# A change to a kernel

A Trainium2 kernel in raw Bass. Each change is traced through the code before it is run; then its result is given, and at the end why.

## The inputs

From the reference program:

~~~python
D_MODEL = 1024
BATCH = 1
SEQ = 256
DEPTH = 2
CTX_LEN = 256
GRID_W = 64
N_MOD = 9
D_FF = 2816
NORM_EPS = 1e-6
RWKV_HEAD = 64
D_RWKV = 3 * D_MODEL // 4
RWKV_HEADS = D_RWKV // RWKV_HEAD
DECAY_RANK = 64
ICLR_RANK = 64
GATE_RANK = 128
DECAY_SCALE = 0.606531
GN_EPS = 64e-5
D_FOURIER = D_MODEL // 4
FOURIER_GROUPS = 4
FOURIER_GROUP = D_FOURIER // FOURIER_GROUPS
D_A_IN = 3 * D_RWKV + DECAY_RANK + ICLR_RANK + GATE_RANK
D_EVEN_IN = D_A_IN + D_FOURIER
D_MIX_EVEN = D_RWKV + D_FOURIER
D_CONV = 3 * D_MODEL // 4
CONV_WIDTH = 31
POOL_WIDTHS = (2, 4, 8, 16)
D_POOL = D_MODEL // 4
POOL_GROUP = D_POOL // len(POOL_WIDTHS)
D_ODD_IN = 2 * D_CONV + D_POOL
D_MIX_ODD = D_CONV + D_POOL
DN_ALPHA = (2.0 * DEPTH) ** 0.25
DN_BETA = (8.0 * DEPTH) ** -0.25
LN_EPS = 1e-5
RG_WIDTH = D_MODEL
RG_BLOCKS = 16
RG_BLOCK = RG_WIDTH // RG_BLOCKS
CONV_W = 4
RG_C = 8.0
GLA_HEADS = 4
GLA_DK = (D_MODEL // 2) // GLA_HEADS
GLA_DV = D_MODEL // GLA_HEADS
GLA_RANK = 16
MLA_V = 128
def setup_inputs(seed=0):
    out = dict(first_inputs(seed))
    for name, value in second_inputs(seed + 1).items():
        if name != "x":
            out[name + "_2"] = value
    return out
def setup_inputs(seed=0):
    import zlib
    import numpy as np
    out = dict(_drawn_inputs(seed))
    spreads = {}
    factors = {'ctx': 3.627,
     'c_ctx': 5.616,
     'e_k_k': 6.907,
     'e_gn_w': 6.038,
     'e_gn_b': 8.0,
     'o_conv_b': 8.0,
     'o_cnorm_g': 4.989,
     'o_pool_scale': 3.985,
     'mod_b_2': 4.684,
     'conv_b_2': 8.0,
     'rg_ba_2': 31.733,
     'rg_bx_2': 8.0,
     'gla_wa2_2': 3.402,
     'gla_ba_2': 8.0,
     'gla_norm_g_2': 8.0,
     'q_norm_g_2': 8.0,
     'kv_norm_g_2': 8.0}
    for name, (base, spread) in spreads.items():
        noise = np.random.default_rng([zlib.crc32(name.encode()), seed]).standard_normal(out[name].shape)
        drawn = base * np.exp(spread * noise) if base else spread * noise
        out[name] = __import__('jax').numpy.asarray(drawn.astype(out[name].dtype))
    for name, factor in factors.items():
        out[name] = (out[name] * factor).astype(out[name].dtype)
    return out
~~~

## The kernel

This version passes the check below. Parts that the changes do not touch are left out, as marked.

~~~python
from contextlib import ExitStack
import numpy as np
import concourse.bass as bass
from concourse import mybir
ALU = mybir.AluOpType
ACT = mybir.ActivationFunctionType
AX = mybir.AxisListType
F32 = mybir.dt.float32
I32 = mybir.dt.int32
P = 128
D = 1024
DT = D // P
S = 256
FF = 2816
FT = FF // P
PAIRS = FT // 2
NMOD = 9
MT = NMOD * D // P
PRE = 4
# ... lines 20 to 43 left out
def constant_table():
    parts, at, n = [], {}, 0
    def add(name, a):
        nonlocal n
        full = np.zeros((P, a.shape[1]), np.float32)
        full[:a.shape[0]] = a
        parts.append(full)
        at[name] = (n, a.shape[1])
        n += a.shape[1]
# ... lines 53 to 75 left out
        both = np.concatenate([pick(u) for u in up], 1)
# ... lines 77 to 93 left out
    add("eps", np.tile(np.array([[1e-6, 64e-5, 1e-5 / ALPHA ** 2, 1e-5, 1.0, 0.0, np.pi / 2]]), (P, 1)))
# ... lines 95 to 103 left out
        for of in names:
# ... lines 105 to 109 left out
        self.eng, self.sem, self.n = eng, sem, 0
# ... lines 111 to 117 left out
def build(nc, t, out, table_at, stop=None):
    stop = STOP if stop is None else stop
    with ExitStack() as ctx:
        def sb(name, shape, dt=F32):
            return ctx.enter_context(nc.sbuf_tensor(name, shape, dt))
        def sem(name):
            return ctx.enter_context(nc.semaphore(name))
# ... lines 125 to 127 left out
        X = sb("X", [P, 2, DT, S])
        Y = sb("Y", [P, DT, 2 * S])
# ... lines 130 to 140 left out
        PSF = ctx.enter_context(nc.psum_tensor("PS", [P, 8 * 512], F32))
        PS = [PSF[:, 512 * i:512 * (i + 1)] for i in range(8)]
        NORM_PS, SQ_PS = PS[5], PS[4]
# ... lines 144 to 152 left out
        SQ = Y
        PIECES = 4
# ... lines 155 to 157 left out
        def vec(name, i, n=1):
            a = VEC_AT[name] + i
            return VEC[:, a:a + n]
        ident, ones = tab("ident"), tab("ones")
        eps = {e: tab("eps")[:, k:k + 1] for k, e in enumerate(("rms", "gn", "ln", "rms2", "one", "zero", "halfpi"))}
# ... lines 163 to 168 left out
        s_pre = [sem(f"first_modulation_weights_loaded{i}") for i in range(PRE)]
# ... lines 170 to 174 left out
        s_ev = sem("dense_tile_read")
        s_silu = sem("silu_ready")
        s_sq = sem("squares_ready")
        s_ns = sem("norm_sum_done")
        s_rs = sem("root_ready")
        s_xr = sem("x_ready")
        s_y = sem("y_ready")
        s_yl = sem("y_of_first_sequence_ready")
# ... lines 183 to 188 stand in the diff
        count = {"w": 0, "t": PRE, "silu": 0, "sums": 0}
        def ffn(gu, down, T, groups, mod, k, scale):
            tiles = 2 if T == S else 4
            sec = dict(kind="ffn", gu=gu.rearrange("(k p) n -> p k n", p=P), down=down.rearrange("(k p) n -> p k n", p=P),
                       T=T, groups=groups, w0=count["w"], t0=count["t"], silu0=count["silu"], per=tiles, mod=mod, k=k,
                       scale=scale)
            sec["ends"] = [sec["t0"] + tiles * (j + 1) for j in range(PAIRS)]
            sec["ends"] += [sec["ends"][-1] + 2 * (j + 1) for j in range(4)]
            sec["t1"] = sec["ends"][-1]
            count["w"] += PAIRS + 4
            count["t"] = sec["t1"]
            count["silu"] += FT
            plan.append(sec)
            return sec
        def small_ffn(gu, down, groups, mod, k, scale):
            n_ = PAIRS + 4
            sec = dict(kind="small", gu=gu.rearrange("(k p) n -> p k n", p=P), down=down.rearrange("(k p) n -> p k n", p=P),
                       T=S, groups=groups, w0=count["w"], t0=count["t"], n0=count["sums"], i=count["sums"] // n_, mod=mod,
                       k=k, scale=scale)
            sec["fa0"] = sec["i"] * (3 * PAIRS + 4)
            sec["fd0"] = sec["i"] * (5 * PAIRS + 6 * 4)
            sec["td"] = sec["t0"] + 7 * PAIRS
            sec["ends"] = [sec["t0"] + 7 * (j + 1) for j in range(n_)]
            sec["t1"] = sec["ends"][-1]
            count["w"] += n_
            count["t"] = sec["t1"]
            count["sums"] += n_
            plan.append(sec)
            return sec
# ... lines 218 to 237 left out
        def wide(c, kt, cols=2 * P):
            return wslot(c)[:, 0:kt * cols].rearrange("p (k n) -> p k n", k=kt)
        HT = S // 2
# ... lines 241 to 265 left out
        def block_bank(b, q):
            at = HT * q if b[0] == b[1] else 0
# ... lines 268 to 307 left out
        NT, TQ, CH = 2, RT // 2, 4
# ... lines 309 to 332 left out
        def bank(t, s, g=0):
# ... lines 334 to 397 left out
        def front_at(seq, t0):
            first, middle, last = FRONT[seq]
            at, n = {}, t0
# ... lines 401 to 410 left out
        def rwkv_plan():
            w = t["e_w_in"][0].rearrange("(k p) n -> p k n", p=P)
            def front(seq):
                at, end = front_at(seq, count["t"])
# ... lines 415 to 433 left out
            def ups(sp):
                sp.wait_ge(s_acc, F[1]["group0"])
                sp.dma_start(JUNK[:, :], t["e_ups"][:, 0:D]).then_inc(s_mix, 16)
                sp.dma_start(WUP_REST, t["e_ups"][:, D:2 * RT * P]).then_inc(s_mix, 16)
# ... lines 438 to 440 left out
            def then(sp):
                sp.wait_ge(s_mm, m["pb"]["t1"])
# ... lines 443 to 448 left out
        def proj_pe(pe, mm, sec, rhs, n_y=None):
            idx = sec["t0"]
            for j, (src, tiles) in enumerate(sec["chunks"]):
                c = sec["w0"] + j
                pe.wait_ge(s_w[c % 2], 32 * (c // 2 + 1))
                kt, n_ = src.shape[1], src.shape[2]
                for q in tiles:
# ... lines 456 to 458 left out
                    for k in range(kt):
                        if n_y and idx == sec["t0"] and k % (DT // PIECES) == 0:
                            pe.wait_ge(s_y, n_y - PIECES + 1 + k // (DT // PIECES))
# ... lines 462 to 465 left out
        def rwkv_scan_pe(pe, mm, seq):
# ... lines 467 to 479 left out
            def keys(n, which):
                def at(g, f, q):
# ... lines 482 to 596 left out
        def rwkv_pe(pe, mm, ph):
            m = mixers["rwkv"]
            for seq in range(2):
                sec = m["pa" if seq == 0 else "pb"]
                at = sec["at"]
# ... lines 602 to 760 left out
        def rwkv_act(act, A, link, ph):
# ... lines 762 to 765 left out
            for seq in range(2):
                sec = m["pa" if seq == 0 else "pb"]
                at = sec["at"]
# ... lines 769 to 827 left out
        def rwkv_scan_dve(dve, V, link, seq):
# ... lines 829 to 839 left out
            def first_b(t, n):
                dve.wait_ge(s_pf[t], e_first.after(n, "B0"))
                of = flat(t, 1).rearrange("p (q d e) -> p q d e", q=TQ, d=2)
# ... lines 843 to 924 left out
        def rwkv_keys_pool(pool, seq):
            at = mixers["rwkv"]["pa" if seq == 0 else "pb"]["at"]
# ... lines 927 to 992 left out
        def rwkv_dve(dve, V, link, ph):
# ... lines 994 to 1004 left out
            for seq in range(2):
                sec = m["pa" if seq == 0 else "pb"]
                at = sec["at"]
# ... lines 1008 to 1083 left out
        def proj_add(dve, V, sec, n_xa=0):
# ... lines 1085 to 1133 left out
        def conv_phases(layer):
            m = mixers["conv"]
            sec = m["pin"]
            n_y = n["y"]
# ... lines 1138 to 1228 left out
            n_rs = bump("rs")
# ... lines 1230 to 1324 left out
        def gla_phases(layer):
            m = mixers["gla"]
            n_y, n_xa = n["y"], n["xa"]
# ... lines 1328 to 1437 left out
            def act(act, A, link):
# ... lines 1439 to 1465 left out
                for i in range(24):
# ... lines 1467 to 1498 left out
                    elif i == 18:
                        for g in range(2):
                            act.wait_ge(s_ge, G_SQ - 4 + 4 * g)
                            A(AI[:, 4 * g:4 * g + 4], AR_[:, 4 * g:4 * g + 4], ACT.Square).then_inc(s_ga, 1)
                    elif i in (19, 20):
                        g = i - 19
                        act.wait_ge(s_gm, G_SQ + g + 1)
                        A(RR[:, 2 * g:2 * g + 2], gbank(G_SQ + g)[:, :].rearrange("p (a b) -> p a b", a=2), ACT.Sqrt,
                          bias=eps["rms2"], scale=1.0 / S).then_inc(s_ga, 1)
            def dve(dve, V, link):
                def say(ins, k):
                    ins.then_inc(s_xr, 1)
                    dve.wait_ge(s_xr, k)
# ... lines 1512 to 1607 left out
        QP = region(4864, [NH, S])
# ... lines 1609 to 1628 left out
        def mla_plan():
# ... lines 1630 to 1641 left out
            def first(sp):
                sp.dma_start(POSI[:, :], t["positions_2"][0:1, :].to_broadcast([HD, S])).then_inc(s_pos, 16)
# ... lines 1644 to 1646 left out
        def mla_phases(layer):
            m = mixers["mla"]
            n_y, n_xa = n["y"], n["xa"]
# ... lines 1650 to 1656 left out
            def pe(pe, mm):
# ... lines 1658 to 1666 left out
                pe.wait_ge(s_xr, n_lat)
# ... lines 1668 to 1703 left out
                pe.wait_ge(s_xr, n_rope)
                pe.wait_ge(s_ev, idx)
                def scores(h):
                    if h == 2:
                        pe.wait_ge(s_xr, n_rest)
                    if h >= 3:
                        pe.wait_ge(s_me, 2 * (h - 2))
                    bank = PS[h % 3]
# ... lines 1712 to 1718 left out
                def turned(h):
# ... lines 1720 to 1722 left out
                    bank = PS[3 + h % 2]
# ... lines 1724 to 1727 left out
                def values(h):
# ... lines 1729 to 1731 left out
                    bank = PS[6 + h % 2]
# ... lines 1733 to 1746 left out
            def act(act, A, link):
# ... lines 1748 to 1757 left out
                A(SQM, CQ, ACT.Square).then_inc(s_ma, 1)
# ... lines 1759 to 1763 left out
                for i in range(16):
                    act.wait_ge(s_mm, idx + 1)
                    if i < 8:
                        A(QN[:, i], PS[idx % 4][:, 0:S], ACT.Copy, scale=192 ** -0.5).then_inc(s_ev, 1)
                    else:
                        A(QP[0:HD, i - 8], PS[idx % 4][0:HD, 0:S], ACT.Copy, scale=192 ** -0.5).then_inc(s_ev, 1)
# ... lines 1770 to 1779 left out
                act.wait_ge(s_xr, n_ang)
# ... lines 1781 to 1799 left out
            def dve(dve, V, link):
                def say(ins, k):
                    ins.then_inc(s_xr, 1)
                    dve.wait_ge(s_xr, k)
# ... lines 1804 to 1824 left out
                for g in range(4):
                    dve.wait_ge(s_mm, idx + 1)
                    V.tensor_tensor(QR[h64, 2 * g:2 * g + 2], PS[idx % 4][h64, :].rearrange("p (a b) -> p a b", a=2),
                                    SIN[h64].unsqueeze(1).to_broadcast([HD, 2, S]), ALU.mult).then_inc(s_ev, 1)
# ... lines 1829 to 1835 left out
                for heads, k in ((slice(0, 2), n_rope), (slice(2, NH), n_rest)):
                    of = QP[h64, heads]
# ... lines 1838 to 1870 left out
        mixers = {}
        five, four = [0, 0, 1, 0, 0, 1, 0, 0, 1, 0, 0] + [0, 1, 0, 1], [0, 0, 0, 1, 0, 0, 0, 1, 0, 0, 0] + [0, 1, 0, 1]
        F = [ffn(f1[0], d1[0], 2 * S, [2, 2, 2, 2, 2, 2, 3, 3, 4, 4, 4] + [5, 5, 5, 5], 0, 2, 0.5)]
# ... lines 1874 to 1886 left out
        for sec in F:
            sec["group0"] = group0
            group0 += sum(sec["groups"])
        assert group0 == len(ADA_GROUPS)
        chunk_uses = [used for sec in F[1:] for used in sec["groups"]]
        used_in = [u for u, used in enumerate(chunk_uses) if used]
        fetch = [[] for _ in chunk_uses]
        for g, last in enumerate(used_in[2:], 2):
            free_at = used_in[g - 2] + 1
            for i in range(GROUP):
# ... lines 1897 to 1903 stand in the diff
            n[name] += PIECES if name == "y" else 1
            return n[name]
        def sum_squares(T, scale, e, centred=False):
            seqs = T // S
            for i in range(PIECES):
                ks = slice(DT // PIECES * i, DT // PIECES * (i + 1))
# ... lines 1910 to 1935 stand in the diff
            n_rs = sum_squares(S, 1.0 / D, "ln", centred=True)
# ... lines 1937 to 1943 stand in the diff
        def mixer(name, layer):
            if name in mixers:
                add("gates", layer, 5, 1.0, False)
                if "phases" in mixers[name]:
# ... lines 1948 to 1954 stand in the diff
            norm(0, 1, 2 * S)
            mixer("rwkv", 0)
            if stop == 1:
                return
            norm(0, 2, S, 1)
            feed(1, 0, 2, 0.5)
            norm(1, 0, S, 2)
            feed(2, 1, 0, 0.5)
# ... lines 1963 to 1966 left out
            n_rs = sum_squares(S, 1.0 / D, "rms")
            add("first_sums", 4)
            n["nx"] += PIECES
            x_scales[bump("xa")] = (vec("final_g", 0, DT), None)
            add("layer_norm", n_rs, vec("final_g", 0, DT), None, (2, 0), bump("y"), n["nx"])
            if stop == 2:
                return
            for layer in (2, 3):
                at = 24 * (layer - 2)
                feed(2 * layer, layer, 0, 0.5)
# ... lines 1977 to 1983 stand in the diff
        n_final = n["xa"]
        block = ctx.enter_context(nc.Block())
        @block.sync
        def _(sp):
            sp.dma_start(X[:, :, :, :].rearrange("p s k n -> p (s k n)"), t["xT"]).then_inc(s_x, 16)
            for c in range(PRE):
# ... lines 1990 to 2005 left out
            for sec in plan:
# ... lines 2007 to 2029 left out
                else:
                    if "first" in sec:
                        sec["first"](sp)
                    for j, (src, tiles) in enumerate(sec["chunks"]):
                        c = sec["w0"] + j
                        free(c)
                        kt, n = src.shape[1], src.shape[2]
                        ns = slice(0, n)
                        halves = [(slice(0, kt // 2), ns), (slice(kt // 2, kt), ns)] if kt > 1 else \
                            [(slice(0, 1), slice(0, n // 2)), (slice(0, 1), slice(n // 2, n))]
                        for ks, cs in halves:
                            sp.dma_start(wide(c, kt, n)[:, ks, cs], src[:, ks, cs]).then_inc(s_w[c % 2], 16)
# ... lines 2042 to 2045 left out
            for i in range(PIECES):
                ks = slice(DT // PIECES * i, DT // PIECES * (i + 1))
                sp.wait_ge(s_xa, n_final + 1 + i)
                sp.dma_start(out[:, ks.start * S:ks.stop * S], X[:, 0, ks].rearrange("p k n -> p (k n)")).then_inc(s_out, 16)
            sp.wait_ge(s_out, 16 * PIECES)
        @block.gpsimd
        def _(pool):
# ... lines 2053 to 2061 left out
            def small_ffn(sec):
                for u in range(PAIRS + 4):
                    for g, i in fetch[(PAIRS + 4) * sec["i"] + u]:
                        pool.wait_ge(s_mm, sec["t0"] + 7 * u)
                        row_tile(g, i)
            pool.wait_ge(s_mm, PRE)
            pool.dma_start(C2_ROWS, t["c_2"].to_broadcast([P, D])).then_inc(s_c2, 16)
# ... lines 2069 to 2075 left out
            for i, name in enumerate(("c", "c_2")):
                pool.dma_start(CB[:, i], t[name].to_broadcast([P, D])).then_inc(s_c2, 16)
# ... lines 2078 to 2083 left out
        def _(pe):
# ... lines 2085 to 2097 left out
            def ffn(sec, n_y):
                T, w0, t0, per = sec["T"], sec["w0"], sec["t0"], sec["per"]
                def unit(u, dyn):
                    c = w0 + u
                    n_w = 32 * (c // 2 + 1)
                    pe.wait_ge(s_w[c % 2], n_w if dyn is None else dyn * 16 + n_w)
                    for q in range(2):
                        for g in range(2):
                            idx = t0 + per * u + (2 * q + g if per == 4 else q)
                            bank = PS[idx % 4]
                            if per == 4 or g == 0:
                                wait_bank(idx, None if dyn is None else dyn * per)
                            o = bank[:, :] if per == 4 else bank[:, g * S:(g + 1) * S]
                            for k in range(DT):
                                if u == 0 and q == 0 and g == 0 and k % (DT // PIECES) == 0:
                                    pe.wait_ge(s_y, n_y - PIECES + 1 + k // (DT // PIECES))
                                last = mm(o, gate_up(c)[:, g, k, q * P:(q + 1) * P], Y[:, k, 0:T],
                                          start=(k == 0), stop=(k == DT - 1))
                            if per == 4 or g == 1:
                                last.then_inc(s_mm, 1)
                with steps(pe, 0, PAIRS - 1, 2) as j:
                    for u in range(2):
                        unit(u, j)
                unit(PAIRS - 1, None)
                pe.wait_ge(s_ev, t0 + per * PAIRS)
                td = t0 + per * PAIRS
                with steps(pe, 0, 4, 2) as j:
                    for u in range(2):
                        c = w0 + PAIRS + u
                        pe.wait_ge(s_w[c % 2], j * 16 + 32 * (c // 2 + 1))
                        for q in range(2):
                            idx = td + 2 * u + q
                            wait_bank(idx, j * 2)
                            for k in range(FT):
# ... lines 2132 to 2138 stand in the diff
                    if p == 1:
                        if u:
                            pe.wait_ge(s_fa, fa - 1)
                        else:
# ... lines 2143 to 2166 left out
                for u in range(PAIRS):
# ... lines 2168 to 2170 left out
                    for p in FIRST_ORDER if u == 0 else ORDER:
                        left, right, b = PRODUCT[p]
                        gate_waits(u, p)
                        for q in range(2):
                            for k in range(4):
                                if u == 0 and q == 0 and p < 3 and k % 2 == 0:
                                    pe.wait_ge(s_y, n_y - PIECES + 2 * p - 1 + k // 2)
# ... lines 2178 to 2181 left out
                def down_waits(d, p):
# ... lines 2183 to 2188 left out
                    elif p == 3:
                        pe.wait_ge(s_s4, n_ + 1)
                        pe.wait_ge(s_ev, td + 7 * d)
# ... lines 2192 to 2207 left out
                for d in range(4):
# ... lines 2209 to 2211 left out
                    for p in ORDER:
                        left, right, b = PRODUCT[p]
                        down_waits(d, p)
                        for k in range(PAIRS):
# ... lines 2216 to 2221 stand in the diff
                for k in range(kt):
                    if k % (kt // len(n_sq)) == 0:
                        pe.wait_ge(s_sq, n_sq[k // (kt // len(n_sq))])
                    last = mm(to[:, 0:T], ones, src[:, k, 0:T], start=(k == 0), stop=(k == kt - 1))
                last.then_inc(s_ns, 1)
            pe.wait_ge(s_tab, 16)
            pe.wait_ge(s_sc, 1)
            columns(0)
            columns(1)
            first = True
            for ph in phases:
# ... lines 2233 to 2239 stand in the diff
                        columns(2)
                        columns(3)
                        first = False
                elif ph[0] == "xsum":
                    pe.wait_ge(s_rs, ph[2])
                    for k in range(DT):
                        for q, v in ph[1][k]:
                            pe.wait_ge(q, v)
                        last = mm(NORM_PS[:, 0:S], ones, X[:, 0, k], start=(k == 0), stop=(k == DT - 1))
                    last.then_inc(s_ns, 1)
# ... lines 2250 to 2255 left out
        def _(act):
            A = nc.scalar.activation
            link = Chain(act, s_act)
            def ffn(sec):
                T, t0, per, k0 = sec["T"], sec["t0"], sec["per"], sec["silu0"]
                def gate(f, u, dyn):
                    idx = t0 + (2 * u if per == 4 else u)
                    act.wait_ge(s_mm, idx + 1 if dyn is None else dyn * (per // 2) + (idx + 1))
                    back = t0 + (per // 2) * (u - 1)
                    if dyn is not None:
                        act.wait_ge(s_ev, dyn * (per // 2) + back)
                    elif back > 0:
                        act.wait_ge(s_ev, back)
                    bank = idx if dyn is None else idx + per
                    A(SIL[:, u % 2, 0:T], PS[bank % 4][:, 0:T], ACT.Silu).then_inc(s_silu, 1)
                gate(0, 0, None)
                gate(1, 1, None)
# ... lines 2273 to 2279 stand in the diff
                        norm_scale(A, n_xa)
                    fd = fd0 + 5 * u
                    act.wait_ge(s_mm, product_done(sec, u, 1))
                    act.wait_ge(s_fd, fd - 1 if u else fd)
                    A(halves(C1), both_banks(BX), ACT.Copy).then_inc(s_fa, 1)
                    act.wait_ge(s_mm, product_done(sec, u, 2))
                    if u:
                        act.wait_ge(s_fd, fd - 2)
                    A(halves(S0), both_banks(BX), ACT.Silu).then_inc(s_fa, 1)
                    act.wait_ge(s_fd, fd + 5)
                    A(C12, C12, ACT.Silu).then_inc(s_fa, 1)
                for d in range(4):
                    fd = fd0 + 5 * PAIRS + 6 * d
# ... lines 2293 to 2306 stand in the diff
                    act.wait_ge(s_xr, n_x)
                A(RS[:, 0:T], bank[:, 0:T], ACT.Sqrt, bias=eps[e], scale=scale).then_inc(s_rs, 1)
            def modulated(src, layer, k, n_nx):
                sh = MOD[:, layer, 8 * k:8 * (k + 1)] if k is not None else GS[:, 1]
                for i in range(PIECES):
                    act.wait_ge(s_nx, n_nx - PIECES + 1 + i)
                    for j in range(i * DT // PIECES, (i + 1) * DT // PIECES):
                        ins = A(Y[:, j, src], (Y[:, j, src] if k is not None else X[:, 0, j]), ACT.Identity,
                                bias=sh[:, j:j + 1], scale=GS[:, int(src.start > 0), j:j + 1])
                    ins.then_inc(s_y, 1)
            def rms(layer, k, T, n_rs, g, n_y, n_nx):
                if T > S:
# ... lines 2319 to 2325 stand in the diff
                for i in range(PIECES):
                    act.wait_ge(s_nx, n_nx - PIECES + 1 + i)
                    for j in range(i * DT // PIECES, (i + 1) * DT // PIECES):
                        ins = A(X[:, 0, j], X[:, 0, j], ACT.Identity, bias=b[:, j:j + 1], scale=g[:, j:j + 1])
                    ins.then_inc(s_xa, 1)
            act.dma_start(VEC[:, :], t["vectors"]).then_inc(s_vec, 16)
            act.dma_start(CT[:], t["table"][:, 0:ncols]).then_inc(s_tab, 16)
            for i, name in enumerate(("c", "c_ctx")):
                act.dma_start(CB[:, i], t[name].to_broadcast([P, D])).then_inc(s_cb, 16)
            act.wait_ge(s_vec, 16)
            A(SC[:, 0, :], vec("c", 0, DT), ACT.Silu)
            A(SC[:, 1, :], vec("c_ctx", 0, DT), ACT.Silu).then_inc(s_sc, 1)
            act.wait_ge(s_tab, 16)
            first = True
            for ph in phases:
                if ph[0] == "ffn":
                    act.wait_ge(s_c2, 16)
                    A(C2_ROWS, C2_ROWS, ACT.Silu).then_inc(s_sc, 1)
                    ffn(F[ph[1]])
                elif ph[0] == "small":
# ... lines 2346 to 2352 stand in the diff
                elif ph[0] == "layer_norm":
                    layer_norm(*ph[1:])
                elif ph[0] == "squares":
                    squares(*ph[1:])
                elif ph[0] == "root":
                    root(*ph[1:])
# ... lines 2359 to 2368 left out
        def _(dve):
# ... lines 2370 to 2400 left out
            def first_mods():
# ... lines 2402 to 2408 left out
                dve.wait_ge(s_ev, PRE)
            def gates(layer, k, w, ctx_too):
                for s, m in ((0, layer), (1, 4))[:2 if ctx_too else 1]:
                    g = MOD[:, m, 8 * k:8 * k + 8]
                    if layer < 2:
# ... lines 2414 to 2420 stand in the diff
                    for _ in range(slot):
                        ada(done[0])
                        done[0] += 1
                dve.wait_ge(s_sc, 3)
                for u in range(PAIRS):
                    n_ = sec["groups"][u]
                    for q in range(2):
                        rows(n_ // 2 if q else n_ - n_ // 2)
                        idx = t0 + per * u + (2 * q if per == 4 else q)
                        f = 2 * u + q
                        dve.wait_ge(s_silu, k0 + f + 1)
                        if per == 4:
                            dve.wait_ge(s_mm, idx + 2)
                        up = PS[(idx + 1) % 4][:, :] if per == 4 else PS[idx % 4][:, S:2 * S]
                        V.tensor_tensor(H[:, f, 0:T], SIL[:, q, 0:T], up, ALU.mult).then_inc(s_ev, per // 2)
                gates(0, 2, 0.5, True)
                td = t0 + per * PAIRS
# ... lines 2438 to 2443 stand in the diff
                        for s in range(T // S):
                            ins = V.scalar_tensor_tensor(X[:, s, n], PS[idx % 4][:, s * S:(s + 1) * S], HG[:, s, n:n + 1],
                                                         X[:, s, n], ALU.mult, ALU.add)
                        ins.then_inc(s_ev, 1)
                dve.wait_ge(s_ev, sec["t1"])
# ... lines 2449 to 2451 left out
            def sum1(sec, u):
                c, w = sec["w0"] + u, blocks(sec, u)
                dve.wait_ge(s_w[c % 2], 32 * (c // 2 + 1))
                V.tensor_tensor(w["S1"], w["A21"], w["A22"], ALU.add).then_inc(s_s1, 1)
            def sum2(sec, u):
                w = blocks(sec, u)
                dve.wait_ge(s_s1, sec["n0"] + u + 1)
                V.tensor_tensor(w["S2"], w["S1"], w["A11"], ALU.subtract).then_inc(s_s2, 1)
            def sum3(sec, u):
                w = blocks(sec, u)
                V.tensor_tensor(w["S3"], w["A11"], w["A21"], ALU.subtract).then_inc(s_s3, 1)
            def sum4(sec, u):
                w = blocks(sec, u)
                dve.wait_ge(s_s2, sec["n0"] + u + 1)
                V.tensor_tensor(w["S4"], w["A12"], w["S2"], ALU.subtract).then_inc(s_s4, 1)
# ... lines 2467 to 2469 left out
            def token_sums(b, done, n_, n_y=None):
                if n_y:
                    dve.wait_ge(s_y, n_y - PIECES // 2)
                V.tensor_tensor(b["T1"], b["B12"], b["B11"], ALU.subtract).then_inc(done, 1)
                dve.wait_ge(done, n_ + 1)
                if n_y:
                    dve.wait_ge(s_y, n_y)
                V.tensor_tensor(b["T2"], b["B22"], b["T1"], ALU.subtract).then_inc(done, 1)
# ... lines 2478 to 2484 stand in the diff
                    dve.wait_ge(s_sc, 4)
                def hidden_sums(j):
                    dve.wait_ge(s_ev, t0 + 7 * (j + 1))
# ... lines 2488 to 2525 left out
                if n_xa:
                    dve.wait_ge(s_xa, n_xa)
                for d in range(4):
# ... lines 2529 to 2535 stand in the diff
                    early, late = slice(0, HT), slice(HT, S)
                    def add_to(x, scale, part):
                        return V.scalar_tensor_tensor(x, part, scale, x, ALU.mult, ALU.add)
                    def of(b):
                        return block_bank(b, 0)
                    if more:
# ... lines 2542 to 2547 stand in the diff
                    sum4(sec, u)
                    if more:
                        ada(g, (2,))
                    dve.wait_ge(s_fd, fd + 2)
                    dve.wait_ge(s_mm, product_done(sec, u, 7))
                    V.tensor_tensor(U3[:, early], U3[:, early], of(BZ), ALU.add).then_inc(s_fd, 1)
                    dve.wait_ge(s_fd, fd + 3)
                    link(add_to(x1[:, early], g1, U3[:, early]))
                    add_to(x1[:, early], g1, of(BQ)).then_inc(s_fd, 1)
# ... lines 2557 to 2560 left out
                    V.tensor_tensor(U4[:, early], C1[:, early], of(BY), ALU.add).then_inc(s_fd, 1)
                    dve.wait_ge(s_fd, fd + 5)
                    link(add_to(x1[:, late], g1, U4[:, early]))
                    add_to(x1[:, late], g1, of(BZ)).then_inc(s_fd, 1)
# ... lines 2565 to 2570 stand in the diff
                dve.wait_ge(s_ev, sec["t1"])
            def first_rms(layer, k, T, n_rs, g, n_y, n_nx):
                kt = DT // PIECES
                dve.wait_ge(s_rs, n_rs)
                link(V.reciprocal(RS[:, 0:T], RS[:, 0:T]))
                for i in range(0, DT, kt):
                    for s in range(2):
                        link(V.tensor_tensor(Y[:, i:i + kt, s * S:(s + 1) * S], X[:, s, i:i + kt],
# ... lines 2579 to 2588 left out
                dve.wait_ge(s_y, n_y)
# ... lines 2590 to 2593 left out
            def normed(dst, s, i):
                kt = DT // PIECES
                return V.tensor_tensor(dst, X[:, s, i:i + kt], RS[:, s * S:(s + 1) * S].unsqueeze(1)
                                       .to_broadcast([P, kt, S]), ALU.mult)
            def rms(layer, k, T, n_rs, g, n_y, n_nx):
                kt = DT // PIECES
                scales(layer, k, T, g)
                dve.wait_ge(s_rs, n_rs)
                s = T // S - 1
                link(V.reciprocal(RS[:, s * S:(s + 1) * S], RS[:, s * S:(s + 1) * S]))
                for i in range(0, DT, kt):
                    normed(Y[:, i:i + kt, s * S:(s + 1) * S], s, i).then_inc(s_nx, 1)
                if s:
# ... lines 2607 to 2609 left out
                    for j in range(DT):
                        ins = V.tensor_scalar(Y[:, j, 0:S], Y[:, j, 0:S], GS[:, 0, j:j + 1],
                                              MOD[:, layer, 8 * k + j:8 * k + j + 1], ALU.mult, ALU.add)
                    ins.then_inc(s_yl, 1)
            def center(n_ns, n_x):
                dve.wait_ge(s_ns, n_ns)
                kt = DT // PIECES
                for i in range(PIECES):
                    x = X[:, 0, kt * i:kt * (i + 1)]
# ... lines 2619 to 2625 stand in the diff
                    link(V.scalar_tensor_tensor(GS[:, 0, :], scale, 1.0, g, ALU.add, ALU.mult))
                    if b is None:
                        link(V.tensor_scalar(GS[:, 1, :], sh, 1.0, None, ALU.mult))
# ... lines 2629 to 2644 stand in the diff
                    first_sums(args[0])
                elif kind == "do":
                    if ph[3]:
                        ph[3](dve, V, link)
                elif kind == "mix":
                    mixers[args[0]]["dve"](dve, V, link, ph)
                elif kind == "rms" and args[5] == PIECES:
                    first_rms(*args)
# ... lines 2653 to 2672 left out
    both = np.stack([np.asarray(inputs[name]).reshape(S, DT, P) for name in ("x", "ctx")])
# ... lines 2674 to 2688 left out
~~~

## The check

Each version is built for the chip and then run in the instruction-level simulator with its race detector on. The run must end, and the outputs must be finite and agree with the reference within bounds. A version can fail by a data race, a semaphore race, a deadlock, NaN or inf, wrong values, a read of memory that it has not written, or a refusal by the build. The simulator fills memory that was never written with NaN and refuses most reads of bytes that still belong to an earlier tile.

## Change 1, to the kernel above

~~~diff
--- before.py
+++ after.py
@@ -183,6 +183,11 @@
         s_nx = sem("normed_piece_ready")
         s_xa = sem("x_scaled")
         s_out = sem("out_written")
+        s_ms = sem("terms_of_mean_added")
+        s_mc = sem("mean_of_six_tiles_subtracted")
+        s_qa = sem("squares_of_six_tiles_added")
+        s_d2 = sem("rest_of_mean_squared")
+        s_lv = sem("variance_ready")
         s_dve = sem("vector_chain")
         s_act = sem("scalar_chain")
         plan = []
@@ -1897,7 +1902,7 @@
                 fetch[free_at + i * (last - free_at) // GROUP].append((F[1]["group0"] + g, i))
         phases = []
         x_scales = {}
-        n = dict(sq=0, ns=0, rs=0, y=0, x=0, nx=0, xa=0)
+        n = dict(sq=0, ns=0, rs=0, y=0, x=0, nx=0, xa=0, qa=0, ms=0)
         def add(kind, *args):
             phases.append((kind, *args))
         def bump(name):
@@ -1910,26 +1915,52 @@
                 add("squares", [X[:, s, ks] for s in range(seqs)], [SQ[:, ks, s * S:(s + 1) * S] for s in range(seqs)],
                     x_waits(ks.stop, n["x"] - PIECES + 1 + i if centred else None))
             bank = SQ_PS if centred else NORM_PS
-            add("sum", T, SQ, DT, [bump("sq") for i in range(PIECES)], n["rs"], bank)
+            n_sq = [bump("sq") for i in range(PIECES)]
+            if done_t[2]:
+                add("added_sum", T, n_sq[-1], n["rs"], done_t[2]["qa"])
+            else:
+                add("sum", T, SQ, DT, n_sq, n["rs"], bank)
             add("root", T, scale, e, bump("ns"), n["y"], n["x"], bank)
             return bump("rs")
+        TERMS, REST2, VAR = Y[:, 0:2, S:2 * S], Y[:, 2, S:2 * S], Y[:, 3, S:2 * S]
+        MEAN_PS, VAR_PS = PS[5], PS[1]
         def x_waits(k=DT, n_x=None):
             n_x = n["x"] if n_x is None else n_x
             left = 7 * ((DT - k) // 2) if done_t[1] else DT - k
             return ([(s_ev, done_t[0] - left)] if done_t[0] > PRE else [(s_x, 16)]) + ([(s_xr, n_x)] if n_x else [])
-        done_t = [PRE, False]
+        done_t = [PRE, False, None]
         def norm(layer, k, T, of=None):
             n_rs = sum_squares(T, 1.0 / D, "rms")
             if of:
                 add("first_sums", of)
             n["nx"] += PIECES if n["y"] else 0
             add("rms", layer, 3 * k, T, n_rs, vec("norm_g", 24 * layer + 8 * k, 8), bump("y"), n["nx"])
-        def feed(i, layer, k, w):
+        def feed(i, layer, k, w, of=None):
             if i:
                 add("gates", layer, 3 * k + 2, w, F[i]["T"] > S)
-            add("ffn" if i == 0 else "small", i, n["y"], n["xa"] if i > 3 else 0)
-            done_t[:] = [F[i]["t1"], i > 0]
+            tail = dict(centred=i > 3, sq=n["sq"], qa=bump("qa"), of=of)
+            if i > 3:
+                tail.update(ms=bump("ms"), ns=bump("ns"), sq=n["sq"])
+                n["sq"] += 3
+            add("ffn" if i == 0 else "small", i, n["y"], n["xa"] if i > 3 else 0, tail)
+            done_t[:] = [F[i]["t1"], i > 0, tail]
         def deepnorm(at, then, of=None):
+            g, b = vec("ln_g_2", at, DT), vec("ln_b_2", at, DT)
+            tail = done_t[2]
+            if tail:
+                add("squares", [X[:, 0, 6:8]], [SQ[:, 6:8, 0:S]], [(s_ev, done_t[0])])
+                n_mean, n_var = bump("ns"), bump("ns")
+                add("late_sums", done_t[0], tail["ms"], tail["qa"], bump("sq"))
+                n["x"] += PIECES
+                n["nx"] += PIECES
+                if then:
+                    x_scales[bump("xa")] = (g, b)
+                add("late_center", n_mean, n_var, tail["ms"], n["x"], g, b, then)
+                add("root", S, 1.0, "ln", None, 0, 0, VAR, tail["ms"])
+                add("layer_norm", bump("rs"), g, b, then, bump("y") if then else None, n["nx"], n["x"])
+                if of:
+                    add("second_sum", of)
+                return
             add("xsum", [x_waits(k + 1) for k in range(DT)], n["rs"], bump("ns"))
             n["x"] += PIECES
             add("center", n["ns"], n["x"])
@@ -1937,7 +1968,6 @@
             if of:
                 add("first_sums", of)
             n["nx"] += PIECES
-            g, b = vec("ln_g_2", at, DT), vec("ln_b_2", at, DT)
             if then:
                 x_scales[bump("xa")] = (g, b)
             add("layer_norm", n_rs, g, b, then, bump("y") if then else None, n["nx"])
@@ -1948,7 +1978,7 @@
                     mixers[name]["phases"](layer)
                 else:
                     add("mix", name, n["y"])
-                done_t[:] = [mixers[name]["t1"], False]
+                done_t[:] = [mixers[name]["t1"], False, None]
         def program():
             norm(0, 0, 2 * S)
             feed(0, 0, 0, 0.5)
@@ -1977,7 +2007,7 @@
                 deepnorm(at, (layer, 3))
                 mixer("gla" if layer == 2 else "mla", layer)
                 deepnorm(at + 8, (layer, 6), 2 * layer + 1)
-                feed(2 * layer + 1, layer, 2, 0.5)
+                feed(2 * layer + 1, layer, 2, 0.5, 6 if layer == 2 else None)
                 deepnorm(at + 16, *(((3, 0), 6) if layer == 2 else (None,)))
         program()
         last_chunk = mixers["rwkv"]["pc"]["w0"] if stop == 1 else F[3]["w0"] if stop == 2 else 10 ** 6
@@ -2132,7 +2162,7 @@
                                 last = mm(PS[idx % 4][:, 0:T], wide(c, FT)[:, k, q * P:(q + 1) * P], H[:, k, 0:T],
                                           start=(k == 0), stop=(k == FT - 1))
                             last.then_inc(s_mm, 1)
-            def small_ffn(sec, n_y):
+            def small_ffn(sec, n_y, tail):
                 t0, td, n0, fa0, fd0, i = [sec[name] for name in ("t0", "td", "n0", "fa0", "fd0", "i")]
                 def gate_waits(u, p):
                     fa, fd = fa0 + 3 * u, fd0 + 5 * u
@@ -2216,6 +2246,33 @@
                             last = mm(block_bank(b, 0), w[left][:, k], HB[right][:, k], start=(k == 0 and p not in (2, 5)),
                                       stop=(k == PAIRS - 1), skip_group_check=p in (2, 5))
                         last.then_inc(s_mm, 1)
+                        if d == 3 and p == 1 and tail["centred"]:
+                            pe.wait_ge(s_ms, tail["ms"])
+                            for k in range(2):
+                                last = mm(MEAN_PS[:, 0:S], ones, TERMS[:, k], start=(k == 0), stop=(k == 1))
+                            last.then_inc(s_ns, 1)
+            def added_sum(T, n_sq, n_rs, n_qa):
+                if n_rs:
+                    pe.wait_ge(s_rs, n_rs)
+                pe.wait_ge(s_qa, n_qa)
+                for k in (0, 1, 6, 7):
+                    if k == 6:
+                        pe.wait_ge(s_sq, n_sq)
+                    last = mm(NORM_PS[:, 0:T], ones, SQ[:, k, 0:T], start=(k == 0), stop=(k == 7))
+                last.then_inc(s_ns, 1)
+            def late_sums(t1, n_ms, n_qa, n_sq):
+                pe.wait_ge(s_qa, n_qa)
+                for k in range(2):
+                    mm(VAR_PS[:, 0:S], ones, SQ[:, k, 0:S], start=(k == 0), stop=False)
+                pe.wait_ge(s_mc, 4 * n_ms)
+                pe.wait_ge(s_ev, t1)
+                for k in (6, 7):
+                    last = mm(MEAN_PS[:, 0:S], ones, X[:, 0, k], start=(k == 6), stop=(k == 7))
+                last.then_inc(s_ns, 1)
+                pe.wait_ge(s_sq, n_sq)
+                for k in (6, 7):
+                    last = mm(VAR_PS[:, 0:S], ones, SQ[:, k, 0:S], start=False, stop=(k == 7))
+                last.then_inc(s_ns, 1)
             def total(T, src, kt, n_sq, n_rs, to):
                 if n_rs:
                     pe.wait_ge(s_rs, n_rs)
@@ -2233,7 +2290,11 @@
                 if ph[0] == "ffn":
                     ffn(F[ph[1]], ph[2])
                 elif ph[0] == "small":
-                    small_ffn(F[ph[1]], ph[2])
+                    small_ffn(F[ph[1]], ph[2], ph[4])
+                elif ph[0] == "added_sum":
+                    added_sum(*ph[1:])
+                elif ph[0] == "late_sums":
+                    late_sums(*ph[1:])
                 elif ph[0] == "sum":
                     total(*ph[1:])
                     if first:
@@ -2273,7 +2334,7 @@
                 with steps(act, 2, FT, 4) as f:
                     for u in range(4):
                         gate(f, u, f)
-            def small_ffn(sec, n_xa):
+            def small_ffn(sec, n_xa, tail):
                 fd0 = sec["fd0"]
                 for u in range(PAIRS):
                     if u == 1 and n_xa:
@@ -2293,14 +2354,22 @@
                     act.wait_ge(s_mm, product_done(sec, PAIRS + d, 1))
                     act.wait_ge(s_fd, fd - 1)
                     A(C1[:, 0:HT], block_bank(BX, 0), ACT.Copy).then_inc(s_fa, 1)
+                if tail["centred"]:
+                    for i in range(3):
+                        act.wait_ge(s_mc, 4 * (tail["ms"] - 1) + i + 1)
+                        A(SQ[:, 2 * i:2 * i + 2, 0:S], X[:, 0, 2 * i:2 * i + 2], ACT.Square).then_inc(s_sq, 1)
+                    A(Y[:, 4, S:S + 1], eps["one"], ACT.Sqrt)
             def squares(src, dst, n_wait, kt=DT):
                 for q, w in n_wait:
                     act.wait_ge(q, w)
                 for i, (o, s_) in enumerate(zip(dst, src)):
                     last = A(o, s_, ACT.Square)
                 last.then_inc(s_sq, 1)
-            def root(T, scale, e, n, n_y, n_x, bank):
-                act.wait_ge(s_ns, n)
+            def root(T, scale, e, n, n_y, n_x, bank, n_lv=None):
+                if n_lv:
+                    act.wait_ge(s_lv, n_lv)
+                else:
+                    act.wait_ge(s_ns, n)
                 if n_y:
                     act.wait_ge(s_y, n_y)
                 if n_x:
@@ -2319,7 +2388,7 @@
                     modulated(slice(S, 2 * S), 4, k, n_nx)
                 else:
                     modulated(slice(0, S), layer, k, n_nx)
-            def layer_norm(n_rs, g, b, then, n_y, n_nx):
+            def layer_norm(n_rs, g, b, then, n_y, n_nx, n_x=None):
                 if then:
                     modulated(slice(0, S), None, None, n_nx)
                     return
@@ -2346,7 +2415,10 @@
                     if ph[1] == 1:
                         act.wait_ge(s_c2, 48)
                         A(CB[:, :], CB[:, :], ACT.Silu).then_inc(s_sc, 1)
-                    small_ffn(F[ph[1]], ph[3])
+                    small_ffn(F[ph[1]], ph[3], ph[4])
+                elif ph[0] == "late_center":
+                    act.wait_ge(s_ns, ph[1])
+                    A(REST2, MEAN_PS[:, 0:S], ACT.Square, scale=1.0 / D).then_inc(s_d2, 1)
                 elif ph[0] == "rms":
                     if ph[6] > PIECES:
                         rms(*ph[1:])
@@ -2414,7 +2486,7 @@
                         link(V.tensor_scalar(HG[:, s, :], g, w, None, ALU.mult))
                     else:
                         link(V.tensor_scalar(HG[:, s, :], g, 1.0, w / ALPHA, ALU.add, ALU.mult))
-            def ffn(sec):
+            def ffn(sec, tail):
                 T, t0, per, k0 = sec["T"], sec["t0"], sec["per"], sec["silu0"]
                 done = [sec["group0"]]
                 def rows(slot):
@@ -2438,6 +2510,8 @@
                 for u in range(4):
                     rows(sec["groups"][PAIRS + u])
                     for q in range(2):
+                        if u == 3 and q == 1:
+                            square_terms(T, tail["sq"])
                         n = 2 * u + q
                         idx = td + n
                         dve.wait_ge(s_mm, idx + 1)
@@ -2478,7 +2552,23 @@
                 dve.wait_ge(done, n_ + 2)
                 V.tensor_tensor(b["T4"], b["B21"], b["T2"], ALU.subtract).then_inc(done, 1)
                 V.tensor_tensor(b["T3"], b["B22"], b["B12"], ALU.subtract).then_inc(done, 1)
-            def small_ffn(sec, n_y, n_xa):
+            def square_terms(T, n_sq):
+                dve.wait_ge(s_sq, n_sq + 2)
+                link(V.tensor_tensor(SQ[:, 0:2, 0:T], SQ[:, 0:2, 0:T], SQ[:, 2:4, 0:T], ALU.add))
+                dve.wait_ge(s_sq, n_sq + 3)
+                V.tensor_tensor(SQ[:, 0:2, 0:T], SQ[:, 0:2, 0:T], SQ[:, 4:6, 0:T], ALU.add).then_inc(s_qa, 1)
+            def mean_terms(td):
+                dve.wait_ge(s_ev, td + 21)
+                link(V.tensor_tensor(TERMS, X[:, 0, 0:2], X[:, 0, 2:4], ALU.add))
+                V.tensor_tensor(TERMS, TERMS, X[:, 0, 4:6], ALU.add).then_inc(s_ms, 1)
+            def subtract_mean(n_ns, n_ms):
+                dve.wait_ge(s_ns, n_ns)
+                for i in range(PIECES):
+                    x = X[:, 0, 2 * i:2 * i + 2]
+                    V.scalar_tensor_tensor(x, MEAN_PS[:, 0:S].unsqueeze(1).to_broadcast([P, 2, S]), -1.0 / (6 * P), x,
+                                           ALU.mult, ALU.add).then_inc(s_mc, 1)
+                dve.wait_ge(s_mc, 4 * n_ms)
+            def small_ffn(sec, n_y, n_xa, tail):
                 i, t0, td, n0, fa0, fd0 = [sec[name] for name in ("i", "t0", "td", "n0", "fa0", "fd0")]
                 g = sec["group0"]
                 if i == 0:
@@ -2529,7 +2619,11 @@
                     u = PAIRS + d
                     fa, fd = fa0 + 3 * PAIRS + d, fd0 + 5 * PAIRS + 6 * d
                     more = sec["groups"][u]
+                    if d == 3 and tail["centred"]:
+                        mean_terms(td)
                     sum2(sec, u)
+                    if d == 3 and tail["centred"]:
+                        subtract_mean(tail["ns"], tail["ms"])
                     sum3(sec, u)
                     x0, x1 = X[:, 0, 2 * d], X[:, 0, 2 * d + 1]
                     g0, g1 = HG[:, 0, 2 * d:2 * d + 1], HG[:, 0, 2 * d + 1:2 * d + 2]
@@ -2542,6 +2636,8 @@
                         ada(g, (0, 1))
                     dve.wait_ge(s_mm, product_done(sec, u, 2))
                     add_to(x0[:, early], g0, of(BX)).then_inc(s_fd, 1)
+                    if d == 3:
+                        square_terms(S, tail["sq"])
                     dve.wait_ge(s_fa, fa + 1)
                     dve.wait_ge(s_mm, product_done(sec, u, 6))
                     V.tensor_tensor(U3[:, early], C1[:, early], of(BY), ALU.add).then_inc(s_fd, 1)
@@ -2565,6 +2661,8 @@
                     link(add_to(x0[:, late], g0, U4[:, early]))
                     if d < 3:
                         sum1(sec, u + 1)
+                    elif tail["of"]:
+                        sum1(F[tail["of"]], 0)
                     dve.wait_ge(s_mm, product_done(sec, u, 3))
                     add_to(x0[:, late], g0, of(BW)).then_inc(s_ev, 7)
                 dve.wait_ge(s_fd, fd0 + 5 * PAIRS + 24)
@@ -2619,7 +2717,21 @@
                     V.scalar_tensor_tensor(x, NORM_PS[:, 0:S].unsqueeze(1).to_broadcast([P, kt, S]), -1.0 / D, x,
                                            ALU.mult, ALU.add).then_inc(s_xr, 1)
                 dve.wait_ge(s_xr, n_x)
-            def layer_norm(n_rs, g, b, then, n_y, n_nx):
+            def late_center(n_mean, n_var, n_ms, n_x, g, b, then):
+                norm_scales(g, b, then)
+                dve.wait_ge(s_ns, n_mean)
+                for i in range(3):
+                    if i == 2:
+                        dve.wait_ge(s_ns, n_var)
+                        dve.wait_ge(s_d2, n_ms)
+                        V.scalar_tensor_tensor(VAR, VAR_PS[:, 0:S], 1.0 / D, REST2, ALU.mult, ALU.subtract).then_inc(s_lv, 1)
+                    rest_subtracted(i)
+                dve.wait_ge(s_xr, n_x - 1)
+            def rest_subtracted(i):
+                x = X[:, 0, 2 * i:2 * i + 2]
+                V.scalar_tensor_tensor(x, MEAN_PS[:, 0:S].unsqueeze(1).to_broadcast([P, 2, S]), -1.0 / D, x,
+                                       ALU.mult, ALU.add).then_inc(s_xr, 1)
+            def norm_scales(g, b, then):
                 if then:
                     layer, k = then
                     scale, sh = MOD[:, layer, 8 * (k + 1):8 * (k + 2)], MOD[:, layer, 8 * k:8 * (k + 1)]
@@ -2629,16 +2741,27 @@
                     else:
                         link(V.scalar_tensor_tensor(GS[:, 1, :], scale, 1.0, b, ALU.add, ALU.mult))
                         link(V.tensor_tensor(GS[:, 1, :], GS[:, 1, :], sh, ALU.add))
+            def layer_norm(n_rs, g, b, then, n_y, n_nx, n_x=None):
+                if n_x is None:
+                    norm_scales(g, b, then)
                 dve.wait_ge(s_rs, n_rs)
                 link(V.reciprocal(RS[:, 0:S], RS[:, 0:S]))
                 kt = DT // PIECES
                 for i in range(0, DT, kt):
+                    if n_x and i == DT - kt:
+                        dve.wait_ge(s_xr, n_x)
                     normed(X[:, 0, i:i + kt], 0, i).then_inc(s_nx, 1)
+                    if n_x and i == kt:
+                        rest_subtracted(PIECES - 1)
             dve.wait_ge(s_vec, 16)
             for ph in phases:
                 kind, args = ph[0], ph[1:]
                 if kind == "ffn":
-                    ffn(F[args[0]])
+                    ffn(F[args[0]], args[3])
+                elif kind == "late_center":
+                    late_center(*args)
+                elif kind == "second_sum":
+                    sum2(F[args[0]], 0)
                 elif kind == "small":
                     small_ffn(F[args[0]], *args[1:])
                 elif kind == "first_sums":
~~~

### Trace

1. Hunks in order.
- New semaphores `s_ms`, `s_mc`, `s_qa`, `s_d2`, `s_lv`; counters `qa`, `ms`.
- `sum_squares`: `added_sum` replaces `sum` after a feed. New names `TERMS`, `REST2`, `VAR` in `Y[:, 0:4, S:2S]`; `MEAN_PS = PS[5]`, `VAR_PS = PS[1]`.
- `feed` builds `tail`; for i > 3 it bumps `ms`, `ns` and adds 3 to `sq`.
- `deepnorm` after a feed: squares of tiles 6:8, `late_sums`, `late_center`, root from `VAR`, `layer_norm`, `second_sum`.
- `feed(5, ...)` gets `of=6`.
- PE: sum of `TERMS` into bank 5 at d=3, p=1; `added_sum` (bank 5); `late_sums` (banks 1, 5).
- ACT: three early squares, a dummy Sqrt into `Y[:, 4, S:S+1]`, root on `s_lv`, `REST2` from bank 5.
- DVE: `square_terms`, `mean_terms`, `subtract_mean`, `late_center`, `rest_subtracted`, `norm_scales`, early `sum1`, late `sum2`.

2. Uncentred feeds (0 to 3). Can `square_terms` wait on squares that depend on later DVE work? It waits `s_sq` at sq+2 and sq+3, pieces 1 and 2 of the following `sum_squares`. Feed 0: piece 2 has k=6, `left = 2`, so it needs `s_ev >= t1-2`. At u=3, q=1 DVE has issued tiles 0 to 6, giving t1-1. Small feeds: `left = 7`, t1-7, reached when d=2 ends; ACT arrives after its d=3 copy, which needs product 1 and `fd - 1`, both earlier. No cycle. `added_sum` reads `SQ` 0,1 after `s_qa`, and 6,7 after `s_sq >= n_sq[-1]`. Tiles 0+2+4, 1+3+5, 6, 7 cover all eight.

3. Arithmetic of the centred path. m6 is the sum of six tiles over `6 * P` = 768, subtracted from all four pieces; tiles 6 and 7 get their down-projection afterwards, which commutes with the shift. Tiles 0 to 5 then sum to zero, so the sum of tiles 6, 7 over D is the remaining mean r. `VAR = sumsq/D - r²` with `REST2 = Square(sum/D)`. Root uses scale 1.0 and eps "ln". The values agree with a layer norm.

4. Counts, feeds 4 to 7, ms = 1 to 4. `subtract_mean` adds 4 to `s_mc`: ACT waits 1, 2, 3 for feed 4 and 13, 14, 15 for feed 7; PE and DVE wait 4 and 16. `s_ns`: one increment in `small_ffn` (`tail["ns"]`), two in `late_sums` (`n_mean`, `n_var`), in bump order. `s_sq`: three early plus one late equals `+= 3` and one bump. `s_d2` and `s_lv` rise once per feed, matching `tail["ms"]`. `s_xr`: three in `late_center`, one in `layer_norm`, equal to PIECES. All agree.

5. d=3 handshake. `mean_terms` waits `s_ev >= td + 21`, links its two adds, raises `s_ms`. PE waits `s_ms` after p=1, sums, raises `s_ns`. `subtract_mean` waits for it before `sum3`. A cycle would need PE to require, directly or through another engine, S3 or anything else that DVE issues after `subtract_mean`, at or before p=1; `ORDER` and most of `down_waits` are left out. `dve.wait_ge(s_mc, 4 * n_ms)` puts the shift of piece 3 before `add_to(x0...)`. The X writes follow the `TERMS` reads through `s_ms` and `s_ns`.

6. X against the squares. `rest_subtracted(0..2)` writes tiles 0:6 after `n_mean`. PE raised that after `s_qa`, which followed `s_sq >= sq+3`, so ACT's early reads are finished. `rest_subtracted(3)` writes tiles 6:8 after `s_rs`, behind `s_lv`, `n_var` and `pe.wait_ge(s_sq, n_sq)`. `normed` pieces 0 to 2 follow `s_xr >= n_x - 1`, piece 3 follows `n_x`. `modulated` overwrites `SQ` behind `s_nx`, after PE's last read. Each is closed by a printed wait.

7. Bank 5, first reuse. `late_sums` rewrites `MEAN_PS` after `pe.wait_ge(s_mc, 4 * n_ms)`, so the `subtract_mean` reads are complete. The `start=True` there is in bank 5, and the open group is in bank 1; the first-matmul flag clears only its own bank, so tiles 6, 7 accumulate properly onto `VAR_PS`. The banks behind BX, BY, BZ, BQ, BW are left out, so their overlap with banks 1 and 5 cannot be settled.

8. Bank 5, readers after `n_mean`. ACT: `act.wait_ge(s_ns, ph[1])`, then `A(REST2, MEAN_PS[:, 0:S], ACT.Square, ...)`. DVE: `dve.wait_ge(s_ns, n_mean)`, then `rest_subtracted(0)` and `rest_subtracted(1)`, each reading `MEAN_PS[:, 0:S]` on all 128 partitions. Does anything separate the two engines? `dve.wait_ge(s_d2, n_ms)` stands inside `if i == 2`, after both reads. ACT's preceding instruction, the square of tiles 6:8, waits only on `s_ev >= t1`; ACT waits on no `s_xr` value before `REST2`. Both engines are released by the same increment. The Trainium skill, "PSUM — Partial Sum Buffer", states that two engines on one bank and quadrant at once raise a collision error, ScalarE reading alongside VectorE reading included, and that colliding readers get wrong data. From feed 4 on, every late norm has two DVE reads of bank 5 unordered with the ACT read: a bank conflict. `rest_subtracted(2)` and `(3)` come after `s_d2` and are clear of it.

9. Bank 1. DVE reads `VAR_PS` after `n_var`, with PE finished there; its other input `REST2` is SBUF, so only one PSUM input. `rest_subtracted(3)` reads bank 5 after `normed` piece 1, while PE may start the next section on the first `s_y`; whether that touches bank 5 lies in omitted lines.

10. New SBUF names. `TERMS` is written by DVE before `s_ms`, `REST2` by ACT before `s_d2`, `VAR` by DVE before `s_lv`; no read precedes its write. Root writes `RS` without its `s_y` and `s_xr` waits, but `s_lv` comes from DVE long after the previous `normed`. The dummy Sqrt writes one float32 column that the printed code never reads. No new allocation. Whether the token blocks share `Y[:, :, S:2S]` is left out.

11. Split of `first_sums`. `sum1(F[6], 0)` takes the place that `sum1(sec, u + 1)` holds at d < 3, waits on `s_w` for chunk `w0`, and raises `s_s1` in sequence; `sum2` waits `n0 + 1`. The body of `first_sums` and `free(c)` are left out. Argument lists for `root`, `layer_norm`, `small_ffn` and `ffn` match their new signatures.

12. Weighing. Counts, arithmetic and SBUF ordering hold on the printed lines, and no wait cycle appears. The one fault shown is step 8: ACT and DVE read bank 5 off one semaphore value with no order between them, on every schedule, first in the norm after feed 4. It is read against read, so it is caught only if the detector applies the bank rule and not just write hazards; that leaves room for a pass. The bank overlaps of steps 7 and 9 would fall in the same class. The forecast is a PSUM bank conflict reported as a data race.

Verdict before the run: it fails with a data race (chance of passing: 38 in 100).

### Result

The version failed with a data race.

~~~text
PsumBankConflict: PSUM bank conflict (core 0): Activation READ(PS) and the earlier DVE READ(PS) both use PSUM bank 5, partitions 0-31, and nothing orders them: the earlier instruction is DVE instruction #2079 and engine Activation is only synchronized with DVE instructions through #2074.
Prior Instruction I-23082 : DVE TensorScalarPtr out=[dt.float32@X_set+512:[[4096, 128], [1, 512]]] in=[dt.float32@PS_set+2560:[[4096, 128], [0, 2], [1, 256]], -0.0009765625, dt.float32@X_set+512:[[4096, 128], [1, 512]]] op0=AluOpType.mult reverse0=False op1=AluOpType.add reverse1=False apply_transpose=False is_tensor_scalar_addr=False is_scalar_tensor_tensor=True is_tensor_tensor_scan=False negate_second_output=False  update:S[x_ready]++1
Current Instruction I-18249 : ACT Activation wait:S[norm_sum_done]>=10 out=[dt.float32@Y_set+1280:[[4096, 128], [1, 256]]] in=[dt.float32@PS_set+2560:[[4096, 128], [1, 256]], 0, 0.0009765625, 0] func=ActivationFunctionType.Square  update:S[rest_of_mean_squared]++1
~~~

## Why change 1 failed

Another version passed the same check. Against the failing version:

~~~diff
--- before.py
+++ after.py
@@ -186,6 +186,7 @@
         s_ms = sem("terms_of_mean_added")
         s_mc = sem("mean_of_six_tiles_subtracted")
         s_qa = sem("squares_of_six_tiles_added")
+        s_dl = sem("rest_of_mean_ready")
         s_d2 = sem("rest_of_mean_squared")
         s_lv = sem("variance_ready")
         s_dve = sem("vector_chain")
@@ -1922,7 +1923,7 @@
                 add("sum", T, SQ, DT, n_sq, n["rs"], bank)
             add("root", T, scale, e, bump("ns"), n["y"], n["x"], bank)
             return bump("rs")
-        TERMS, REST2, VAR = Y[:, 0:2, S:2 * S], Y[:, 2, S:2 * S], Y[:, 3, S:2 * S]
+        TERMS, REST2, VAR, REST = Y[:, 0:2, S:2 * S], Y[:, 2, S:2 * S], Y[:, 3, S:2 * S], Y[:, 4, S:2 * S]
         MEAN_PS, VAR_PS = PS[5], PS[1]
         def x_waits(k=DT, n_x=None):
             n_x = n["x"] if n_x is None else n_x
@@ -2358,7 +2359,7 @@
                     for i in range(3):
                         act.wait_ge(s_mc, 4 * (tail["ms"] - 1) + i + 1)
                         A(SQ[:, 2 * i:2 * i + 2, 0:S], X[:, 0, 2 * i:2 * i + 2], ACT.Square).then_inc(s_sq, 1)
-                    A(Y[:, 4, S:S + 1], eps["one"], ACT.Sqrt)
+                    A(Y[:, 5, S:S + 1], eps["one"], ACT.Sqrt)
             def squares(src, dst, n_wait, kt=DT):
                 for q, w in n_wait:
                     act.wait_ge(q, w)
@@ -2417,8 +2418,8 @@
                         A(CB[:, :], CB[:, :], ACT.Silu).then_inc(s_sc, 1)
                     small_ffn(F[ph[1]], ph[3], ph[4])
                 elif ph[0] == "late_center":
-                    act.wait_ge(s_ns, ph[1])
-                    A(REST2, MEAN_PS[:, 0:S], ACT.Square, scale=1.0 / D).then_inc(s_d2, 1)
+                    act.wait_ge(s_dl, ph[3])
+                    A(REST2, REST, ACT.Square).then_inc(s_d2, 1)
                 elif ph[0] == "rms":
                     if ph[6] > PIECES:
                         rms(*ph[1:])
@@ -2720,6 +2721,8 @@
             def late_center(n_mean, n_var, n_ms, n_x, g, b, then):
                 norm_scales(g, b, then)
                 dve.wait_ge(s_ns, n_mean)
+                V.tensor_scalar(REST, MEAN_PS[:, 0:S], 1.0 / D, None, ALU.mult).then_inc(s_dl, 1)
+                dve.wait_ge(s_dl, n_ms)
                 for i in range(3):
                     if i == 2:
                         dve.wait_ge(s_ns, n_var)
@@ -2729,8 +2732,7 @@
                 dve.wait_ge(s_xr, n_x - 1)
             def rest_subtracted(i):
                 x = X[:, 0, 2 * i:2 * i + 2]
-                V.scalar_tensor_tensor(x, MEAN_PS[:, 0:S].unsqueeze(1).to_broadcast([P, 2, S]), -1.0 / D, x,
-                                       ALU.mult, ALU.add).then_inc(s_xr, 1)
+                V.tensor_tensor(x, x, REST.unsqueeze(1).to_broadcast([P, 2, S]), ALU.subtract).then_inc(s_xr, 1)
             def norm_scales(g, b, then):
                 if then:
                     layer, k = then
~~~

After `late_sums` raises `s_ns` to `n_mean`, two engines read `MEAN_PS = PS[5]` off that one value. ACT runs `A(REST2, MEAN_PS[:, 0:S], ACT.Square, scale=1.0 / D)`. DVE runs `rest_subtracted(0)` and `rest_subtracted(1)`, and its `dve.wait_ge(s_d2, n_ms)` comes only at `i == 2`.

The message names this pair. `PS_set+2560` is 5 × 512. I-23082 writes `X_set+512`, tiles 2:4, with −1/1024: `rest_subtracted(1)`. I-18249 writes `Y_set+1280`, 2 × 512 + 256: `REST2`. It is likely the norm after feed 4.

The rule is in the Trainium skill, "PSUM — Partial Sum Buffer", and the message agrees: two engines must not access one bank and quadrant at once, reads against reads included. In the kernel before the change, `center` read bank 5 on DVE alone, and the centred root read `SQ_PS`, bank 4.

The repair cures it. DVE copies the mean once, `V.tensor_scalar(REST, MEAN_PS[:, 0:S], 1.0 / D, None, ALU.mult).then_inc(s_dl, 1)`; ACT waits on `s_dl` and squares `REST` from SBUF, and `rest_subtracted` subtracts `REST` too. ACT no longer touches bank 5 in this phase.

A chip would be harmed whenever the reads overlap: that page reports status 1004 and mostly wrong data for colliding readers (not run for this kernel).

The trace in hindsight. Step 8 decided it, naming both readers and the misplaced `s_d2` wait.

Step 10's "the printed code never reads" is false: feed 0's matmuls read `Y[:, k, 0:T]` with T = 2 × S = 512, which covers column 256 of tile 4. That read precedes the write and is harmless.

The message settles step 12's doubt: the detector applies the bank rule to two reads. Steps 5, 7, 9, 10 and 11 rested on left-out lines. The passing version keeps the code behind 5, 7 and 11 and passes in the simulator. Step 9's late read of bank 5 by `rest_subtracted(3)` is gone there, so whether it conflicted was not run.

To carry over. When a change gives one PSUM result to both ScalarE and VectorE, check that a semaphore orders the two readers against each other, not only each against the matmul. Two reads released by the same increment can collide in the bank.
